# A change to a kernel

A Trainium2 kernel in raw Bass for eight cores. Each change is traced through the code before it is run; then its result is given, and at the end why.

## The inputs

From the reference program:

~~~python
D_MODEL = 1024
BATCH = 1
SEQ = 256
DEPTH = 1
PLE_DIM = 256
MOBA_HEADS = 8
MOBA_HEAD_DIM = 64
MOBA_BLOCK = 256
MOBA_TOPK = 3
MOBA_Q_CHUNK = 32
ROPE_THETA = 500000.0
PARTIAL_ROT = MOBA_HEAD_DIM // 4
MOBA_W = MOBA_HEADS * MOBA_HEAD_DIM
MLA_HEADS = 8
MLA_Q_LORA = 512
MLA_KV_LORA = 256
MLA_NOPE = 64
MLA_ROPE = 32
MLA_V = 64
MLA_QK = MLA_NOPE + MLA_ROPE
MLA_ROPE_THETA = 10000.0
ATTN_Q_BLOCK = 128
PEER_HEADS = 8
PEER_N_KEYS = 128
PEER_N_EXPERTS = PEER_N_KEYS * PEER_N_KEYS
PEER_KEY_DIM = 256
PEER_TOPK = 16
PEER_TOKEN_CHUNK = 128
N_BRANCH = 2
IN_SPLITS = [MOBA_W, 2 * MOBA_W, 3 * MOBA_W, 3 * MOBA_W + MLA_Q_LORA,
             3 * MOBA_W + MLA_Q_LORA + MLA_KV_LORA,
             3 * MOBA_W + MLA_Q_LORA + MLA_KV_LORA + MLA_ROPE,
             3 * MOBA_W + MLA_Q_LORA + MLA_KV_LORA + MLA_ROPE + D_MODEL]
IN_COLS = 3 * MOBA_W + MLA_Q_LORA + MLA_KV_LORA + MLA_ROPE + N_BRANCH * D_MODEL
DEEPNORM_ALPHA = (2.0 * DEPTH) ** 0.25
NEG_INF = -1e30
def setup_inputs(seed: int = 0) -> dict:
    key = jax.random.key(seed)
    ks = jax.random.split(key, 24)
    f32 = jnp.float32
    L, D = DEPTH, D_MODEL
    def nrm(k, shape, scale):
        return jax.random.normal(k, shape, f32) * scale
    return {
        "x": nrm(ks[0], (BATCH, SEQ, D), 1.0),
        "p": nrm(ks[1], (DEPTH, BATCH, SEQ, PLE_DIM), 1.0),
        "w_in": nrm(ks[2], (L, D, IN_COLS), D ** -0.5),
        "b_gates": nrm(ks[3], (L, N_BRANCH, D), 0.02),
        "mla_q_norm": 1.0 + nrm(ks[4], (L, MLA_Q_LORA), 0.02),
        "w_q_up": nrm(ks[5], (L, MLA_Q_LORA, MLA_HEADS * MLA_QK), MLA_Q_LORA ** -0.5),
        "mla_kv_norm": 1.0 + nrm(ks[6], (L, MLA_KV_LORA), 0.02),
        "w_kv_up": nrm(ks[7], (L, MLA_KV_LORA, MLA_HEADS * (MLA_NOPE + MLA_V)), MLA_KV_LORA ** -0.5),
        "w_branch_moba": nrm(ks[8], (L, MOBA_W, D), MOBA_W ** -0.5),
        "w_branch_mla": nrm(ks[9], (L, MLA_HEADS * MLA_V, D), (MLA_HEADS * MLA_V) ** -0.5),
        "w_out": nrm(ks[10], (L, D, D), D ** -0.5 * DEEPNORM_BETA),
        "ln1_g": 1.0 + nrm(ks[11], (L, D), 0.02),
        "ln1_b": nrm(ks[12], (L, D), 0.02),
        "peer_w_q": nrm(ks[13], (L, D, PEER_HEADS * PEER_KEY_DIM), D ** -0.5),
        "peer_sub_keys": nrm(ks[14], (L, PEER_HEADS, 2, PEER_N_KEYS, PEER_KEY_DIM // 2), (PEER_KEY_DIM // 2) ** -0.5),
        "peer_u": nrm(ks[15], (L, PEER_N_EXPERTS, D), D ** -0.5),
        "peer_v": nrm(ks[16], (L, PEER_N_EXPERTS, D), DEEPNORM_BETA),
        "w_ple_proj": nrm(ks[17], (L, PLE_DIM, D), PLE_DIM ** -0.5 * DEEPNORM_BETA),
        "w_ple_gate": nrm(ks[18], (L, D, D), D ** -0.5),
        "b_ple_gate": nrm(ks[19], (L, D), 0.02),
        "ln2_g": 1.0 + nrm(ks[20], (L, D), 0.02),
        "ln2_b": nrm(ks[21], (L, D), 0.02),
    }
def setup_inputs(seed=0):
    import zlib
    import numpy as np
    out = dict(_drawn_inputs(seed))
    spreads = {}
    factors = {'b_gates': 8.0,
     'mla_q_norm': 7.383,
     'mla_kv_norm': 5.68,
     'b_ple_gate': 30.446,
     'ln2_g': 8.792,
     'ln2_b': 8.126}
    for name, (base, spread) in spreads.items():
        noise = np.random.default_rng([zlib.crc32(name.encode()), seed]).standard_normal(out[name].shape)
        drawn = base * np.exp(spread * noise) if base else spread * noise
        out[name] = __import__('jax').numpy.asarray(drawn.astype(out[name].dtype))
    for name, factor in factors.items():
        out[name] = (out[name] * factor).astype(out[name].dtype)
    return out
~~~

## The kernel

This version passes the check below. Parts that the changes do not touch are left out, as marked.

~~~python
from contextlib import ExitStack
import numpy as np
import concourse.bass as bass
from concourse import mybir
CORES = 8
P = 128
D = 1024
T = 256
NT = T // P
KD = D // P
TC = T // CORES
Q = P // TC
DQ = D // Q
KQ = DQ // P
H = 8
DH = 64
ROT = DH // 4
QLORA, KVLORA, ROPE = 512, 256, 32
DQK = DH + ROPE
W = H * DH
Q0, K0, V0, CQ0, CKV0 = 0, W, 2 * W, 3 * W, 3 * W + QLORA
GATE0 = CKV0 + KVLORA + ROPE
CKR = KVLORA + ROPE
KL, KK, KW = QLORA // P, KVLORA // P, W // P
PH, NK, DKH, TK = 8, 128, 128, 16
HP = 2 * PH
HQ = HP // Q
PLE = 256
KP = PLE // P
EXPERTS = NK * NK
GATHERS = PH * TK // Q
SLOTS = 8
LATE = 2
EXPERTS_FROM = (0, TK // 2, TK)
PLE_EARLY = 3
WE = 4
HALVES = 2
HC = DQ // HALVES
PROJ_BANKS = (2, 6)
ROUTE_BANKS = ((4, 5, 6), (0, 1, 3))
ALPHA = 2.0 ** 0.25
LN_EPS, RMS_EPS = 1e-5, 1e-6
NEG = -1e30
LOWEST = -3.0e38
# ... lines 45 to 47 left out
ALU = mybir.AluOpType
ACT = mybir.ActivationFunctionType
AX_X = mybir.AxisListType.X
M_ID, M_TOK, M_IOTA, M_COLS = 0, P, P + TC, P + TC + TK
HEAD = KD * (T + CKR)
C_POS, C_ROPE = 0, 1
ROPE_W = ROT + ROPE
OWN = NT
C_QN = C_ROPE + (NT + 1) * ROPE_W
C_KVN = C_QN + KL
C_P = C_KVN + KK
C_COLS = C_P + KP * TC
R_GATE, R_LN1, R_PLE, R_LN2 = 0, 2, 4, 5
ROWS = 7
R_POS, R_SEL = ROWS * DQ, ROWS * DQ + T
ROW_CHUNKS = R_SEL // 512
KB = 1024
class Steps:
    def __init__(self, sem):
        self.sem = sem
        self.n = 0
    def done(self, ins):
        ins.then_inc(self.sem, 1)
        self.n += 1
    def wait(self, eng):
        eng.wait_ge(self.sem, self.n)
def memory(nc):
    m = {}
    base = -(-nc.sbuf_base // 32) * 32
    def put(name, shape, off, dt=F32):
        m[name] = nc.alloc_sbuf_tensor_at(name, shape, dt, offset=base + off)
        return off + -(-int(np.prod(shape[1:])) * 4 // 32) * 32
    a, b, c, d = 0, 32 * KB, 64 * KB, 84 * KB
    o = put("w_k", [P, KD, W], a)
    o = put("w_v", [P, KD, W], o)
    assert o <= b
    put("w_br", [P, 2 * KW, D], a)
    put("pwq1", [P, KD, D], a)
    o = put("w_q", [P, KD, W], b)
    o = put("w_cq", [P, KD, QLORA], o)
    assert o <= c
    put("w_gate1", [P, KD, D], b)
    put("pwq0", [P, KD, D], b)
    o = put("w_q_up", [P, KL, H * DQK], c)
    o = put("w_kv_up", [P, KK, 2 * W], o)
    assert o <= d
    o = put("subk", [P, HP, NK], c)
    put("w_ple_proj", [P, HALVES * KP, Q * HC], o)
    put("w_gate0", [P, KD, D], d)
    put("w_out", [P, KD, D], d)
    put("w_ple_gate", [P, KD, D], d)
    for s in range(SLOTS):
        half = SLOTS // 2
        put(f"uv{s}", [P, 2 * D], (b if s < half else a) + s % half * 2 * D * 4)
    o = put("made", [P, M_COLS], d + 32 * KB)
    o = put("steps", [P, P], o, I32)
    o = put("turns", [P, TC], o, I32)
    o = put("count", [P, TK], o, I32)
    o = put("rows", [P, ROWS, DQ], o)
    o = put("mask", [P, T], o)
    o = put("x_own", [P, DQ], o)
# ... lines 109 to 166 left out
    o = put("yT", [P, 2, P], o)
    o = put("sig", [P, 2, DQ], o)
    o = put("mergedT", [P, KQ, P], o)
    o = put("z", [P, DQ], o)
    o = put("h", [P, DQ], o)
    o = put("hT", [P, KQ, P], o)
    assert base + o <= nc.sbuf_usable_end, (base + o, nc.sbuf_usable_end)
    head = m["head"][:, 0:HEAD].rearrange("p (k d) -> p k d", k=KD)
    m["xT"], m["w_ckv"], m["consts"] = head[:, :, 0:T], head[:, :, T:T + CKR], m["head"][:, HEAD:HEAD + C_COLS]
    return m
WIDE = ("w_k", "w_q", "w_v", "w_cq", "w_gate0", "w_gate1", "w_br", "w_out", "pwq0", "pwq1")
BLOCKS = ("w_ple_gate", "w_ple_proj")
GAP = 1024
HEAD_PARTS = (0, HEAD // 2, HEAD + C_COLS)
PIECES = {"head": 2, "rows4": 1, "w_k": 2, "w_q": 1, "w_v": 2, "w_cq": 1, "w_kv_up": 1, "w_q_up": 1,
          "w_gate0": 1, "w_gate1": 1, "w_br": 2, "w_out": 4, "subk": 1, "pwq0": 4, "pwq1": 4, "w_ple_gate": KD,
          "w_ple_proj": HALVES * KP}
SIGNALS = (
    "rows_full rows_ready x_own_full x_own_ready ckv_full k_full q_full cq_full cq_mean_full v_full ckvT_full krT_full kT_full qT_full cqT_full qup_full knT_full "
    "vm_full gate_full qmT_full scores_full probsT_full y_full yT_full branch_full mergedT_full mix_full mean_full "
    "var_full hT_full hrep_full pq_full pqT_full sims_full proj_full rT_full logits_full mean2_full var2_full "
    "ckv_squared cq_squared k_copied q_copied cq_copied krT_ready kT_ready qz_ready v_ready knT_ready vm_ready "
    "qm_split sig_ready probs_ready probsT_ready yT_ready mergedT_ready hT_ready hrep_ready pq_ready pqT_ready "
    "ckv_root cq_root std_ready std2_ready centred bias2_ready gate_exp gelu_ready ple_sig rT_even rT_odd "
    "zeroed steps_made consts_made ckv_ready k_roped q_roped ckvT_ready cqT_ready qm_roped nmax_ready gate_biased y_ready merged_ready "
    "mean_part var_part h_ready experts_ready gate_in dot_ready diag_ready r_ready mean2_part var2_part out_ready "
    "late_experts_ready out_written values_done dve_step").split()
def rope(nc, dve, dv, src, dst, tmp, table, heads, rot, done):
    half = rot // 2
    cos = table[:, 0:half].unsqueeze(1).to_broadcast([P, heads, half])
    sin = table[:, half:rot].unsqueeze(1).to_broadcast([P, heads, half])
    a, b = (tmp[:, i, 0:heads * rot].rearrange("p (h d) -> p h d", d=rot) for i in range(2))
    for part in (slice(0, half), slice(half, rot)):
        dv.done(nc.vector.tensor_tensor(a[:, :, part], src[:, :, part], cos, ALU.mult))
    dv.done(nc.vector.scalar_tensor_tensor(out=b[:, :, 0:half], in0=src[:, :, half:rot], scalar=-1.0, in1=sin, op0=ALU.mult,
                                           op1=ALU.mult))
    dv.done(nc.vector.tensor_tensor(b[:, :, half:rot], src[:, :, 0:half], sin, ALU.mult))
    dv.wait(dve)
    done.done(nc.vector.tensor_tensor(dst, a, b, ALU.add))
    done.wait(dve)
def program(nc, io):
# ... lines 208 to 211 left out
    pT = m["consts"][:, C_P:C_P + KP * TC].rearrange("p (k t) -> p k t", k=KP)
    rows, small = m["rows"], m["small"]
    ss, rs = small[:, 0:NT], small[:, NT:2 * NT]
    cq_ss, cq_rs = small[:, 4:5], small[:, 5:6]
# ... lines 216 to 220 left out
    with ExitStack() as ctx:
        ps = [ctx.enter_context(nc.psum_tensor(f"bank{b}", [P, 512], F32)) for b in range(8)]
        s = {n: ctx.enter_context(nc.semaphore(n)) for n in SIGNALS}
        loaded = {n: [ctx.enter_context(nc.semaphore(f"{n}_piece{i}_in")) for i in range(count)] for n, count in PIECES.items()}
        v_in = [ctx.enter_context(nc.semaphore(f"late_v{i}_in")) for i in range(LATE)]
        uv_in = [ctx.enter_context(nc.semaphore(f"uv_slot{i}_in")) for i in range(SLOTS)]
        block = ctx.enter_context(nc.Block())
        def tile(bank, c, a, b):
            return ps[bank][c * TC:(c + 1) * TC, a:b]
        def cut(x, c):
            return x[:, c * TC:(c + 1) * TC]
        def arrived(eng, name, k=0):
            steps = m[name].shape[1] // PIECES[name]
            if k % steps == 0:
                eng.wait_ge(loaded[name][k // steps], 16)
        @block.sync
        def _(sp):
            def load(name, pieces=None):
                steps = m[name].shape[1] // PIECES[name]
                for i in range(PIECES[name]) if pieces is None else pieces:
                    k = slice(i * steps, (i + 1) * steps)
                    sp.dma_start(m[name][:, k], io[name][:, k]).then_inc(loaded[name][i], 16)
            for i in range(PIECES["head"]):
                part = slice(HEAD_PARTS[i], HEAD_PARTS[i + 1])
                sp.dma_start(m["head"][:, part], io["head"][:, part]).then_inc(loaded["head"][i], 16)
            for name in ("rows4", "w_k", "w_q", "w_cq", "w_v", "w_kv_up", "w_q_up", "w_gate0"):
                load(name)
            sp.wait_ge(s["cq_full"], 1)
            load("w_gate1")
            sp.wait_ge(s["v_full"], 1)
            load("w_br")
            sp.wait_ge(s["gate_full"], 1)
            load("w_out")
            sp.wait_ge(s["gate_full"], 2)
            load("pwq0")
            sp.wait_ge(s["qup_full"], 1)
            sp.wait_ge(s["vm_full"], NT)
            load("subk")
            sp.wait_ge(s["branch_full"], 2)
            load("pwq1")
            sp.wait_ge(s["mix_full"], 1)
            load("w_ple_gate", range(PLE_EARLY))
            sp.wait_ge(s["out_ready"], 1)
            sp.dma_start(io["out"], m["y_out"][:]).then_inc(s["out_written"], 16)
            sp.wait_ge(s["out_written"], 16)
        @block.gpsimd
        def _(pool):
            def gather(dst, table, index, arrived):
                pool.indirect_dma_start(out=dst, out_offset=None, in_=table, in_offset=bass.IndirectOffsetOnAxis(ap=index, axis=0)
                                        ).then_inc(arrived, 16)
            nc.gpsimd.iota(m["steps"][:], pattern=[[-1, P]], base=0, channel_multiplier=1)
            nc.gpsimd.iota(m["count"][:], pattern=[[1, TK]], base=0, channel_multiplier=0).then_inc(s["steps_made"], 1)
            for g in range(GATHERS - LATE):
                if g in EXPERTS_FROM:
                    pool.wait_ge(s["experts_ready"], EXPERTS_FROM.index(g) + 1)
                if g >= SLOTS:
                    pool.wait_ge(s["values_done"], g - SLOTS + 1)
                else:
                    pool.wait_ge(s["pq_full"], g // (SLOTS // 2) + 1)
                gather(m[f"uv{g % SLOTS}"][:], io["uv"], m["expert"][:, g:g + 1], uv_in[g % SLOTS])
            halves = io["uv"].rearrange("e (w d) -> (e w) d", w=2)
            pool.wait_ge(s["late_experts_ready"], 1)
            for w in range(2):
                for i in range(LATE):
                    g = GATHERS - LATE + i
                    pool.wait_ge(s["values_done"], g - SLOTS + 1)
                    gather(m[f"uv{g % SLOTS}"][:, w * D:(w + 1) * D], halves, m["half_row"][:, w, i:i + 1],
                           (uv_in[g % SLOTS], v_in[i])[w])
            for k in range(PLE_EARLY, KD):
                pool.dma_start(m["w_ple_gate"][:, k], io["w_ple_gate"][:, k]).then_inc(loaded["w_ple_gate"][k], 16)
            for k in range(HALVES * KP):
                pool.dma_start(m["w_ple_proj"][:, k], io["w_ple_proj"][:, k]).then_inc(loaded["w_ple_proj"][k], 16)
        @block.tensor
        def _(pe):
            def all_tokens(name, bank, full):
                cols = m[name].shape[2]
                for k in range(KD):
                    arrived(pe, name, k)
                    for n in range(NT):
                        last = nc.tensor.matmul(ps[bank + n][:, 0:cols], m["xT"][:, k, n * P:(n + 1) * P],
                                                m[name][:, k, :], start=(k == 0), stop=(k == KD - 1))
                last.then_inc(full, 1)
            def quartered(bank, at, cols, stationary, name, first=True, begin=0, steps=None):
                steps = m[name].shape[1] if steps is None else steps
                for k in range(steps):
                    arrived(pe, name, begin + k)
                    for c in range(Q):
                        last = nc.tensor.matmul(tile(bank, c, at, at + cols), stationary(k),
                                                m[name][:, begin + k, c * cols:(c + 1) * cols],
                                                start=(first and k == 0), stop=(k == steps - 1))
                return last
            def turn(bank, at, x, width=P):
                return nc.tensor.transpose(ps[bank][0:width, at:at + P], x, ident)
            own = lambda k: m["xT"][:, k, 0:TC]
            of = lambda x: lambda k: cut(m[x][:, k % KQ, :], k // KQ)
            for k in range(KD):
                if k % (KD // PIECES["head"]) == 0:
                    pe.wait_ge(loaded["head"][k // (KD // PIECES["head"])], 16)
                for n in range(NT):
                    last = nc.tensor.matmul(ps[n][:, 0:CKR], m["xT"][:, k, n * P:(n + 1) * P], m["w_ckv"][:, k, :],
                                            start=(k == 0), stop=(k == KD - 1))
            last.then_inc(s["ckv_full"], 1)
            arrived(pe, "rows4")
            for i in range(ROW_CHUNKS):
                nc.tensor.matmul(ps[4 + i][:, :], m["rows4"][:, R_SEL:R_SEL + P], m["rows4"][:, i * 512:(i + 1) * 512],
                                 start=True, stop=True).then_inc(s["rows_full"], 1)
            all_tokens("w_k", 2, s["k_full"])
            pe.wait_ge(s["consts_made"], 1)
            for k in range(KD):
                c, i = divmod(k, KQ)
                last = nc.tensor.matmul(tile(7, c, i * P, (i + 1) * P), own(k), ident, start=True, stop=True)
            last.then_inc(s["x_own_full"], 1)
            pe.wait_ge(s["ckv_ready"], NT)
            for k in range(KK):
                for n in range(NT):
                    last = turn(0, (k * NT + n) * P, m["ckv"][:, n, k * P:(k + 1) * P])
            last.then_inc(s["ckvT_full"], 1)
            for n in range(NT):
                last = turn(1, n * P, m["ckv"][:, n, KVLORA:CKR], ROPE)
            last.then_inc(s["krT_full"], 1)
            quartered(6, 0, P, own, "w_q").then_inc(s["q_full"], 1)
            pe.wait_ge(s["x_own_ready"], 1)
            quartered(7, 0, P, own, "w_cq").then_inc(s["cq_full"], 1)
            for n in range(NT):
                pe.wait_ge(s["k_roped"], n + 1)
                for c in range(KW):
                    last = turn(2 + n, c * P, m["k"][:, n, c * P:(c + 1) * P])
                last.then_inc(s["kT_full"], 1)
            pe.wait_ge(s["cq_copied"], 1)
            turn(7, P, m["cq"][:]).then_inc(s["cqT_full"], 1)
            pe.wait_ge(s["q_roped"], 1)
            turn(6, P, m["q"][:]).then_inc(s["qT_full"], 1)
            all_tokens("w_v", 4, s["v_full"])
            pe.wait_ge(s["kT_ready"], NT)
            pe.wait_ge(s["cq_squared"], 1)
            nc.tensor.matmul(ps[3][:, 0:1], m["avg"][:], cq_ss, start=True, stop=True).then_inc(s["cq_mean_full"], 1)
            arrived(pe, "w_kv_up")
            pe.wait_ge(s["ckvT_ready"], 1)
            pe.wait_ge(s["krT_ready"], 1)
            for c in range(KW):
                for k in range(KK):
                    last = nc.tensor.matmul(ps[c // 2][:, c % 2 * T:(c % 2 + 1) * T],
                                            m["w_kv_up"][:, k, c * P:(c + 1) * P], m["ckvT"][:, k, :],
                                            start=(k == 0), stop=(k == KK - 1))
                if c % 2:
                    last.then_inc(s["knT_full"], 1)
            pe.wait_ge(s["cq_root"], 1)
            for n in range(NT):
                for k in range(KK):
                    last = nc.tensor.matmul(ps[2 + n][:, 0:W], m["ckvT"][:, k, n * P:(n + 1) * P],
                                            m["w_kv_up"][:, k, W:2 * W], start=(k == 0), stop=(k == KK - 1))
                last.then_inc(s["vm_full"], 1)
            pe.wait_ge(s["cqT_ready"], 1)
            quartered(7, 2 * P, 2 * DQK, lambda k: cut(m["cqT"], k), "w_q_up").then_inc(s["qup_full"], 1)
            pe.wait_ge(s["qz_ready"], 1)
            pe.wait_ge(s["v_ready"], NT)
            for e in range(2):
                for c in range(Q):
                    last = nc.tensor.matmul(tile(4, c, e * T, (e + 1) * T), cut(m["qz"][:, e, :], c), m["kT"][:, c, :],
                                            start=True, stop=True)
            last.then_inc(s["scores_full"], 1)
            pe.wait_ge(s["vm_ready"], NT)
            quartered(2, 0, DQ, own, "w_gate0").then_inc(s["gate_full"], 1)
            pe.wait_ge(s["qm_roped"], 2)
            turn(7, 0, m["qm"][:, 0:P])
            for e in range(2):
                last = turn(7, (1 + e) * P, m["qm"][:, P + e * ROPE:P + (e + 1) * ROPE], ROPE)
            last.then_inc(s["qmT_full"], 1)
            pe.wait_ge(s["qm_split"], 1)
            pe.wait_ge(s["knT_ready"], 2)
            for e in range(2):
                for c in range(Q):
                    nc.tensor.matmul(tile(5, c, e * T, (e + 1) * T), cut(m["qnz"][:, e, :], c), m["knT"][:, c, :],
                                     start=True, stop=False)
                    last = nc.tensor.matmul(tile(5, c, e * T, (e + 1) * T), cut(m["qrT"][:, e, :], c), m["krT"][:],
                                            start=False, stop=True)
            last.then_inc(s["scores_full"], 1)
            for b in range(2):
                pe.wait_ge(s["probs_ready"], 2 * b + 2)
                for e in range(2):
                    for n in range(NT):
                        last = turn(6 + b, (e * NT + n) * P, m["probs"][:, 2 * b + e, n * P:(n + 1) * P])
                last.then_inc(s["probsT_full"], 1)
            quartered(3, 0, DQ, own, "w_gate1").then_inc(s["gate_full"], 1)
            for b, values in enumerate(("v", "vm")):
                pe.wait_ge(s["probsT_ready"], b + 1)
                for e in range(2):
                    for n in range(NT):
                        for c in range(Q):
                            h = 2 * c + e
                            last = nc.tensor.matmul(tile(b, c, e * DH, (e + 1) * DH), cut(m["probsT"][:, 2 * b + e, n, :], c),
                                                    m[values][:, n, h * DH:(h + 1) * DH], start=(n == 0), stop=(n == NT - 1))
                last.then_inc(s["y_full"], 1)
            for b in range(2):
                pe.wait_ge(s["y_ready"], 2 * b + 2)
                turn(b, P, m["y"][:, b, :]).then_inc(s["yT_full"], 1)
            for b in range(2):
                pe.wait_ge(s["yT_ready"], b + 1)
                quartered(4 + b, 0, DQ, lambda k: cut(m["yT"][:, b, :], k), "w_br", begin=b * KW, steps=KW).then_inc(s["branch_full"], 1)
            pe.wait_ge(s["merged_ready"], 1)
            for i in range(KQ):
                last = turn(6, i * P, m["z"][:, i * P:(i + 1) * P])
            last.then_inc(s["mergedT_full"], 1)
            pe.wait_ge(s["mergedT_ready"], 1)
            quartered(7, 0, DQ, of("mergedT"), "w_out").then_inc(s["mix_full"], 1)
            pe.wait_ge(s["mean_part"], 1)
            nc.tensor.matmul(ps[0][:, 0:1], m["avg"][:], sums[:, 0:1], start=True, stop=True).then_inc(s["mean_full"], 1)
            pe.wait_ge(s["var_part"], 1)
            nc.tensor.matmul(ps[0][:, 2:3], m["avg"][:], squares[:, 0:1], start=True, stop=True).then_inc(s["var_full"], 1)
            pe.wait_ge(s["h_ready"], 1)
            for i in range(KQ):
                last = turn(1, i * P, m["h"][:, i * P:(i + 1) * P])
            last.then_inc(s["hT_full"], 1)
            def repeat(c):
                nc.tensor.matmul(ps[(2, 7)[c // 2]][:, c % 2 * DQ:(c % 2 + 1) * DQ], m["select"][:, c].rearrange("p j t -> p (j t)"),
                                 m["h"][:], start=True, stop=True).then_inc(s["hrep_full"], 1)
            repeat(0)
            pe.wait_ge(s["hT_ready"], 1)
            for e, (pq, turned, sims) in enumerate(ROUTE_BANKS):
                quartered(pq, 0, 2 * DKH, of("hT"), f"pwq{e}").then_inc(s["pq_full"], 1)
                pe.wait_ge(s["pq_ready"], e + 1)
                for i in range(2):
# ... lines 443 to 448 left out
                for i in range(2):
                    for c in range(Q):
                        last = nc.tensor.matmul(tile(sims, c, i * NK, (i + 1) * NK), cut(m["pqT"][:, 2 * e + i, :], c),
                                                m["subk"][:, HQ * c + 2 * e + i, :], start=True, stop=True)
                last.then_inc(s["sims_full"], 1)
                if e == 0:
                    repeat(2)
                    repeat(3)
            for c in range(Q):
                nc.tensor.matmul(tile(4, c, 0, DQ), cut(ident, c), rows[:, R_PLE, :], start=True, stop=False)
            for g in range(GATHERS):
                pe.wait_ge(s["diag_ready"], g + 1)
# ... lines 461 to 471 left out
            pe.wait_ge(s["rT_odd"], 1)
            quartered(4, 0, DQ, of("rT"), "w_ple_gate", first=False).then_inc(s["logits_full"], 1)
            for i in range(HALVES):
                for k in range(KP):
# ... lines 476 to 481 left out
            for i in range(HALVES):
                first, final = i == 0, i == HALVES - 1
                pe.wait_ge(s["mean2_part"], i + 1)
                mean = nc.tensor.matmul(ps[0][:, 0:1], m["avg"][:], sums2[:, i:i + 1], start=first, stop=final)
                if final:
                    mean.then_inc(s["mean2_full"], 1)
                pe.wait_ge(s["var2_part"], i + 1)
                square = nc.tensor.matmul(ps[3][:, 0:1], m["avg"][:], squares2[:, i:i + 1], start=first, stop=final)
            square.then_inc(s["var2_full"], 1)
        @block.scalar
        def _(act):
            def copy(dst, src):
                return nc.scalar.activation(dst, src, ACT.Copy)
            def spread(i, z, centred, var_part, var_full, std_ready):
                nc.scalar.activation(warm[:, 0:1], ident[:, 0:1], ACT.Sqrt)
                act.wait_ge(centred, 1)
                nc.scalar.activation(m["squared"][:], z, ACT.Square, accum_out=squares[:, i:i + 1]).then_inc(var_part, 1)
                act.wait_ge(var_full, 1)
                nc.scalar.activation(root[:, i:i + 1], ps[0][:, 2:3], ACT.Sqrt, bias=ln_eps).then_inc(std_ready, 1)
            act.wait_ge(s["ckv_full"], 1)
            for n in range(NT):
                nc.scalar.activation(m["sig"][:, n, :], ps[n][:, 0:KVLORA], ACT.Square,
                                     accum_out=ss[:, n:n + 1]).then_inc(s["ckv_squared"], 1)
            act.wait_ge(s["zeroed"], 1)
            act.wait_ge(s["ckv_squared"], NT)
            nc.scalar.activation(rs, ss, ACT.Sqrt, bias=rms_eps, scale=1.0 / KVLORA).then_inc(s["ckv_root"], 1)
            for i in range(ROW_CHUNKS):
                act.wait_ge(s["rows_full"], i + 1)
                chunk = rows[:].rearrange("p r d -> p (r d)")[:, i * 512:min((i + 1) * 512, ROWS * DQ)]
                copy(chunk, ps[4 + i][:, 0:chunk.shape[1]]).then_inc(s["rows_ready"], 1)
            act.wait_ge(s["k_full"], 1)
# ... lines 513 to 528 left out
            for e in range(2):
                r = slice(e * DH, (e + 1) * DH)
                last = copy(m["qz"][r, e, :], ps[6][r, P:2 * P])
            last.then_inc(s["qz_ready"], 1)
            act.wait_ge(s["v_full"], 1)
            for n in range(NT):
# ... lines 535 to 540 left out
            for n in range(NT):
                act.wait_ge(s["vm_full"], n + 1)
                copy(m["vm"][:, n, :], ps[2 + n][:, 0:W]).then_inc(s["vm_ready"], 1)
            act.wait_ge(s["qmT_full"], 1)
            for e in range(2):
# ... lines 546 to 558 left out
            for b in range(2):
                act.wait_ge(s["gate_biased"], b + 1)
                nc.scalar.activation(m["sig"][:, b, :], m["sig"][:, b, :], ACT.Sigmoid).then_inc(s["sig_ready"], 1)
            act.wait_ge(s["mergedT_full"], 1)
            copy(m["mergedT"][:].rearrange("p i t -> p (i t)"), ps[6][:, 0:DQ]).then_inc(s["mergedT_ready"], 1)
# ... lines 564 to 597 left out
        def _(dve):
            dv = Steps(s["dve_step"])
            ckv_ready, k_roped, q_roped, qm_roped = (Steps(x) for x in (s["ckv_ready"], s["k_roped"], s["q_roped"], s["qm_roped"]))
            def table(which, rot):
                o = C_ROPE + which * ROPE_W + (0 if rot == ROT else ROT)
                return m["consts"][:, o:o + rot]
            def scale_and_shift(i, z, gain, std_ready, out, done):
                dv.done(nc.vector.tensor_tensor(out, z, rows[:, gain, :], ALU.mult))
                dve.wait_ge(std_ready, 1)
                dv.done(nc.vector.reciprocal(root[:, i:i + 1], root[:, i:i + 1]))
                dv.wait(dve)
                nc.vector.scalar_tensor_tensor(out=out, in0=out, scalar=root[:, i:i + 1], in1=rows[:, gain + 1, :],
                                               op0=ALU.mult, op1=ALU.add).then_inc(done, 1)
            nc.vector.memset(rms_eps, RMS_EPS)
            nc.vector.memset(ln_eps, LN_EPS)
# ... lines 613 to 615 left out
            dve.wait_ge(s["steps_made"], 1)
            dv.done(nc.vector.tensor_scalar(ident, m["steps"][:], 0, None, ALU.is_equal))
            dv.done(nc.vector.tensor_copy(iota16, m["count"][:]))
            dv.done(nc.vector.tensor_scalar(m["turns"][:], m["steps"][:, 0:TC], TC - 1, None, ALU.bitwise_and))
            dv.wait(dve)
            dv.done(nc.vector.tensor_scalar(tok, m["turns"][:], 0, None, ALU.is_equal))
            dv.wait(dve)
            nc.vector.tensor_copy(m["select"][:], ident.rearrange("p (c t) -> p c t", c=Q).unsqueeze(2).to_broadcast([P, Q, Q, TC]))
            nc.vector.tensor_scalar(m["avg"][:].rearrange("p (j t) -> p j t", j=Q), tok.unsqueeze(1).to_broadcast([P, Q, TC]),
                                    1.0 / D, None, ALU.mult)
            dve.wait_ge(loaded["head"][1], 16)
            dve.wait_ge(s["rows_ready"], ROW_CHUNKS)
# ... lines 628 to 632 left out
            for n in range(NT):
                dv.done(nc.vector.tensor_scalar(m["ckv"][:, n, 0:KVLORA], ps[n][:, 0:KVLORA], rs[:, n:n + 1], None, ALU.mult))
                rope(nc, dve, dv, ps[n][:, KVLORA:CKR].unsqueeze(1), m["ckv"][:, n, KVLORA:CKR].unsqueeze(1), m["rope_tmp"],
                     table(n, ROPE), 1, ROPE, ckv_ready)
# ... lines 637 to 639 left out
                rope(nc, dve, dv, x, x, m["rope_tmp"], table(n, ROT), H, ROT, k_roped)
            dve.wait_ge(s["ckvT_full"], 1)
            nc.vector.tensor_tensor(m["ckvT"][:], ps[0][:, :].rearrange("p (k t) -> p k t", t=T),
                                    m["consts"][:, C_KVN:C_KVN + KK].unsqueeze(2).to_broadcast([P, KK, T]),
                                    ALU.mult).then_inc(s["ckvT_ready"], 1)
            dve.wait_ge(s["q_copied"], 1)
            x = m["q"][:].rearrange("p (h d) -> p h d", d=DH)[:, :, 0:ROT]
            rope(nc, dve, dv, x, x, m["rope_tmp"], table(OWN, ROT), 2, ROT, q_roped)
            dve.wait_ge(s["cq_root"], 1)
            dv.done(nc.vector.reciprocal(cq_rs, cq_rs))
            dve.wait_ge(s["cqT_full"], 1)
            nc.vector.tensor_tensor(m["cqT"][:].rearrange("p (c t) -> p c t", c=Q),
                                    ps[7][:, P:2 * P].rearrange("p (c t) -> p c t", c=Q),
                                    m["consts"][:, C_QN:C_QN + KL].unsqueeze(2).to_broadcast([P, KL, TC]),
                                    ALU.mult).then_inc(s["cqT_ready"], 1)
            dv.wait(dve)
            dve.wait_ge(s["qup_full"], 1)
            qm_roped.done(nc.vector.tensor_scalar(m["qm"][:], ps[7][:, 2 * P:2 * P + 2 * DQK], cq_rs, None, ALU.mult))
            qm_roped.wait(dve)
            x = m["qm"][:, P:2 * DQK].rearrange("p (e d) -> p e d", e=2)
            rope(nc, dve, dv, x, x, m["rope_tmp"], table(OWN, ROPE), 2, ROPE, qm_roped)
            for i in range(4):
                b, e = divmod(i, 2)
                dve.wait_ge(s["scores_full"], b + 1)
                dv.done(nc.vector.tensor_tensor_reduce(
                    out=m["probs"][:, i, :], in0=ps[4 + b][:, e * T:(e + 1) * T], in1=m["mask"][:],
                    scale=(DH ** -0.5, DQK ** -0.5)[b], scalar=LOWEST, op0=ALU.add, op1=ALU.max, accum_out=mx[:, i:i + 1]))
                dv.wait(dve)
                nc.vector.tensor_scalar(nmx[:, i:i + 1], mx[:, i:i + 1], -1.0, None, ALU.mult).then_inc(s["nmax_ready"], 1)
            dve.wait_ge(s["gate_full"], 1)
            nc.vector.tensor_tensor(m["sig"][:, 0, :], ps[2][:, 0:DQ], rows[:, R_GATE, :], ALU.add).then_inc(s["gate_biased"], 1)
            dve.wait_ge(s["probs_ready"], 4)
            dv.done(nc.vector.reciprocal(rden, den))
            dv.wait(dve)
            for b in range(2):
                dve.wait_ge(s["y_full"], b + 1)
                for e in range(2):
                    i = 2 * b + e
                    nc.vector.tensor_scalar(m["y"][:, b, e * DH:(e + 1) * DH], ps[b][:, e * DH:(e + 1) * DH],
                                            rden[:, i:i + 1], None, ALU.mult).then_inc(s["y_ready"], 1)
            dve.wait_ge(s["gate_full"], 2)
            nc.vector.tensor_tensor(m["sig"][:, 1, :], ps[3][:, 0:DQ], rows[:, R_GATE + 1, :], ALU.add).then_inc(s["gate_biased"], 1)
            for b in range(2):
                dve.wait_ge(s["sig_ready"], b + 1)
                dve.wait_ge(s["branch_full"], b + 1)
                dv.done(nc.vector.tensor_tensor(m["sig"][:, b, :], ps[4 + b][:, 0:DQ], m["sig"][:, b, :], ALU.mult))
            dv.wait(dve)
            nc.vector.tensor_tensor(m["z"][:], m["sig"][:, 0, :], m["sig"][:, 1, :], ALU.add).then_inc(s["merged_ready"], 1)
            dve.wait_ge(s["mix_full"], 1)
            nc.vector.scalar_tensor_tensor(out=m["z"][:], in0=m["x_own"][:], scalar=ALPHA, in1=ps[7][:, 0:DQ], op0=ALU.mult,
                                           op1=ALU.add, accum_out=sums[:, 0:1]).then_inc(s["mean_part"], 1)
            dve.wait_ge(s["mean_full"], 1)
            nc.vector.tensor_scalar(m["z"][:], m["z"][:], ps[0][:, 0:1], None, ALU.subtract).then_inc(s["centred"], 1)
            dve.wait_ge(s["centred"], 1)
            scale_and_shift(0, m["z"][:], R_LN1, s["std_ready"], m["h"][:], s["h_ready"])
# ... lines 695 to 708 left out
            def name_experts(e, lo, hi):
                n, these = hi - lo, slice(lo, hi)
                dv.done(nc.vector.tensor_scalar(m["bab"][:, e, 0, these], m["bpos"][:, e, these], 4, None, ALU.logical_shift_right))
                dv.done(nc.vector.tensor_scalar(m["bab"][:, e, 1, these], m["bpos"][:, e, these], TK - 1, None, ALU.bitwise_and))
                dv.wait(dve)
                dv.done(nc.vector.tensor_copy(m["babf"][:, e, :, these], m["bab"][:, e, :, these]))
# ... lines 715 to 721 left out
                dv.wait(dve)
                dv.done(nc.vector.tensor_reduce(m["key"][:, e, :, these], eq, AX_X, ALU.add))
                dv.wait(dve)
                nc.vector.scalar_tensor_tensor(out=m["expert"][:, e * TK + lo:e * TK + hi], in0=m["key"][:, e, 0, these],
                                               scalar=float(NK), in1=m["key"][:, e, 1, these], op0=ALU.mult,
                                               op1=ALU.add).then_inc(s["experts_ready"], 1)
            for e in range(2):
                dve.wait_ge(s["sims_full"], e + 1)
# ... lines 730 to 734 left out
                dv.done(nc.vector.tensor_tensor(m["cand"][:, e, :].rearrange("p (a b) -> p a b", a=TK),
                                                m["topv"][:, 2 * e, :].unsqueeze(2).to_broadcast(grid),
                                                m["topv"][:, 2 * e + 1, :].unsqueeze(1).to_broadcast(grid), ALU.add))
                dv.wait(dve)
                cand, cand2, best, bpos = m["cand"][:, e, :], m["cand2"][:, e, :], m["best"][:, e, :], m["bpos"][:, e, :]
# ... lines 740 to 754 left out
            dv.done(nc.vector.scalar_tensor_tensor(out=m["expert_last"][:], in0=m["key"][:, 1, 0, last], scalar=float(NK),
                                                   in1=m["key"][:, 1, 1, last], op0=ALU.mult, op1=ALU.add))
            dv.wait(dve)
            dv.done(nc.vector.tensor_scalar(m["half_row"][:, 0, :], m["expert_last"][:], 2.0, None, ALU.mult))
            nc.vector.tensor_scalar(m["half_row"][:, 1, :], m["expert_last"][:], 2.0, 1.0, ALU.mult,
                                    ALU.add).then_inc(s["late_experts_ready"], 1)
            nc.vector.tensor_scalar(nbest, m["best"][:, :, 0], -1.0, None, ALU.mult).then_inc(s["gate_in"], 1)
            dve.wait_ge(s["gate_exp"], 1)
            dv.done(nc.vector.reciprocal(inverse, total))
            dv.wait(dve)
            for e in range(2):
                dv.done(nc.vector.tensor_scalar(m["gates"][:, e * TK:(e + 1) * TK], m["ex"][:, e, :], inverse[:, e:e + 1],
                                                None, ALU.mult))
            dv.wait(dve)
            def diagonal(g):
                dve.wait_ge(s["gelu_ready"], g + 1)
                if g >= WE:
                    dve.wait_ge(s["values_done"], g - WE + 1)
                nc.vector.tensor_scalar(m["w_diag"][:, g % WE, :], tok, m["act_gelu"][:, g:g + 1], m["gates"][:, g:g + 1],
                                        ALU.mult, ALU.mult).then_inc(s["diag_ready"], 1)
# ... lines 775 to 786 left out
            nc.vector.scalar_tensor_tensor(out=m["r"][:], in0=m["h"][:], scalar=ALPHA, in1=ps[7][:, 0:DQ],
                                           op0=ALU.mult, op1=ALU.add).then_inc(s["r_ready"], 1)
            dve.wait_ge(s["rT_full"], 2)
            nc.vector.tensor_copy(m["rT"][:, 1, :], ps[5][:, 0:P]).then_inc(s["rT_odd"], 1)
            dve.wait_ge(s["ple_sig"], 1)
            dve.wait_ge(s["r_ready"], 1)
            for i in range(HALVES):
# ... lines 794 to 797 left out
                nc.vector.scalar_tensor_tensor(out=m["z2"][:, half], in0=m["z2"][:, half], scalar=1.0, in1=m["r"][:, half],
                                               op0=ALU.mult, op1=ALU.add, accum_out=sums2[:, i:i + 1]).then_inc(s["mean2_part"], 1)
            dve.wait_ge(s["mean2_full"], 1)
            dv.done(nc.vector.tensor_scalar(mean_neg, ps[0][:, 0:1], -1.0, None, ALU.mult))
            dv.wait(dve)
            nc.vector.scalar_tensor_tensor(out=var_bias, in0=ps[0][:, 0:1], scalar=mean_neg, in1=ln_eps, op0=ALU.mult,
                                           op1=ALU.add).then_inc(s["bias2_ready"], 1)
            dve.wait_ge(s["mean2_part"], HALVES)
            dv.done(nc.vector.scalar_tensor_tensor(out=m["y_out"][:], in0=m["z2"][:], scalar=ps[0][:, 0:1], in1=rows[:, R_LN2, :],
                                                   op0=ALU.subtract, op1=ALU.mult))
            dve.wait_ge(s["std2_ready"], 1)
            dv.done(nc.vector.reciprocal(root[:, 1:2], root[:, 1:2]))
            dv.wait(dve)
            nc.vector.scalar_tensor_tensor(out=m["y_out"][:], in0=m["y_out"][:], scalar=root[:, 1:2], in1=rows[:, R_LN2 + 1, :],
                                           op0=ALU.mult, op1=ALU.add).then_inc(s["out_ready"], 1)
def token_order(core):
    return np.roll(np.arange(T), -core * TC)
def constants(core):
    c = np.zeros((P, C_P), np.float32)
    order = token_order(core)
    own = np.tile(order[:TC], Q)
    c[:, C_POS] = own
    for n, pos in enumerate([order[:P], order[P:], own]):
        o = C_ROPE + n * ROPE_W
        for rot, theta in ((ROT, 500000.0), (ROPE, 10000.0)):
            inv = np.power(np.float32(theta), -np.arange(0, rot, 2, dtype=np.float32) / np.float32(rot))
            ang = pos.astype(np.float32)[:, None] * inv[None, :].astype(np.float32)
            cos, sin = np.cos(ang), np.sin(ang)
            c[:, o:o + rot] = np.concatenate([cos, sin], axis=1)
            o += rot
    return c
def kernel(**inputs):
# ... lines 830 to 832 left out
    def tall(w):
        return w.reshape(-1, P, w.shape[1]).transpose(1, 0, 2)
# ... lines 835 to 837 left out
    kv_up = i["w_kv_up"][0].reshape(KVLORA, H, 2, DH).transpose(0, 2, 1, 3)
    pwq = tall(i["peer_w_q"][0]).reshape(P, KD, Q, 2, 2 * DKH)
    ple_proj = tall(i["w_ple_proj"][0]).reshape(P, KP, Q, HALVES, HC).transpose(0, 3, 1, 2, 4)
    row = [i["b_gates"][0][0], i["b_gates"][0][1]] + [i[n][0] for n in ("ln1_g", "ln1_b", "b_ple_gate", "ln2_g", "ln2_b")]
# ... lines 842 to 859 left out
    rows = np.stack(row).reshape(ROWS, Q, DQ).transpose(1, 0, 2).reshape(Q, ROWS * DQ)
# ... lines 861 to 869 left out
    for core in range(CORES):
# ... lines 871 to 874 left out
        own = {"head": np.concatenate([head, const, tall(i["p"][0, 0][t].T).reshape(P, KP * TC)], axis=1),
               "rows4": np.concatenate([rows, np.tile(token_order(core).astype(np.float32), (Q, 1)), groups], axis=1)}
# ... lines 877 to 879 left out
    for name, a in feeds[0].items():
# ... lines 881 to 883 left out
        ap = nc.dram_tensor(name, a.shape, mybir.dt.from_np(a.dtype), kind="ExternalInput").ap()
# ... lines 885 to 889 left out
    io["out"] = nc.dram_tensor("out_dram", (P, DQ), F32, kind="ExternalOutput").ap()
# ... lines 891 to 895 left out
~~~

## The check

Each version is built for the chip and then run in the instruction-level simulator with its race detector on. The run must end, and the outputs must be finite and agree with the reference within bounds. A version can fail by a data race, a semaphore race, a deadlock, NaN or inf, wrong values, a read of memory that it has not written, or a refusal by the build. The simulator fills memory that was never written with NaN and refuses most reads of bytes that still belong to an earlier tile.

## Change 1, to the kernel above

~~~diff
--- before.py
+++ after.py
@@ -251,11 +251,11 @@
             load("w_br")
             sp.wait_ge(s["gate_full"], 1)
             load("w_out")
-            sp.wait_ge(s["gate_full"], 2)
-            load("pwq0")
             sp.wait_ge(s["qup_full"], 1)
             sp.wait_ge(s["vm_full"], NT)
             load("subk")
+            sp.wait_ge(s["gate_full"], 2)
+            load("pwq0")
             sp.wait_ge(s["branch_full"], 2)
             load("pwq1")
             sp.wait_ge(s["mix_full"], 1)
@@ -300,14 +300,14 @@
                         last = nc.tensor.matmul(ps[bank + n][:, 0:cols], m["xT"][:, k, n * P:(n + 1) * P],
                                                 m[name][:, k, :], start=(k == 0), stop=(k == KD - 1))
                 last.then_inc(full, 1)
-            def quartered(bank, at, cols, stationary, name, first=True, begin=0, steps=None):
+            def quartered(bank, at, cols, stationary, name, first=True, begin=0, steps=None, final=True):
                 steps = m[name].shape[1] if steps is None else steps
                 for k in range(steps):
                     arrived(pe, name, begin + k)
                     for c in range(Q):
                         last = nc.tensor.matmul(tile(bank, c, at, at + cols), stationary(k),
                                                 m[name][:, begin + k, c * cols:(c + 1) * cols],
-                                                start=(first and k == 0), stop=(k == steps - 1))
+                                                start=(first and k == 0), stop=(final and k == steps - 1))
                 return last
             def turn(bank, at, x, width=P):
                 return nc.tensor.transpose(ps[bank][0:width, at:at + P], x, ident)
@@ -351,6 +351,8 @@
             pe.wait_ge(s["q_roped"], 1)
             turn(6, P, m["q"][:]).then_inc(s["qT_full"], 1)
             all_tokens("w_v", 4, s["v_full"])
+            pe.wait_ge(s["qz_ready"], 1)
+            quartered(6, 2 * P, DQ, own, "w_gate0").then_inc(s["gate_full"], 1)
             pe.wait_ge(s["kT_ready"], NT)
             pe.wait_ge(s["cq_squared"], 1)
             nc.tensor.matmul(ps[3][:, 0:1], m["avg"][:], cq_ss, start=True, stop=True).then_inc(s["cq_mean_full"], 1)
@@ -379,13 +381,13 @@
                     last = nc.tensor.matmul(tile(4, c, e * T, (e + 1) * T), cut(m["qz"][:, e, :], c), m["kT"][:, c, :],
                                             start=True, stop=True)
             last.then_inc(s["scores_full"], 1)
-            pe.wait_ge(s["vm_ready"], NT)
-            quartered(2, 0, DQ, own, "w_gate0").then_inc(s["gate_full"], 1)
             pe.wait_ge(s["qm_roped"], 2)
             turn(7, 0, m["qm"][:, 0:P])
             for e in range(2):
                 last = turn(7, (1 + e) * P, m["qm"][:, P + e * ROPE:P + (e + 1) * ROPE], ROPE)
             last.then_inc(s["qmT_full"], 1)
+            pe.wait_ge(s["vm_ready"], NT)
+            quartered(3, 0, DQ, own, "w_gate1", steps=KD // 2, final=False)
             pe.wait_ge(s["qm_split"], 1)
             pe.wait_ge(s["knT_ready"], 2)
             for e in range(2):
@@ -395,13 +397,15 @@
                     last = nc.tensor.matmul(tile(5, c, e * T, (e + 1) * T), cut(m["qrT"][:, e, :], c), m["krT"][:],
                                             start=False, stop=True)
             last.then_inc(s["scores_full"], 1)
+            quartered(3, 0, DQ, lambda k: own(KD // 2 + k), "w_gate1", first=False, begin=KD // 2,
+                      steps=KD // 2).then_inc(s["gate_full"], 1)
+            pe.wait_ge(s["gate_biased"], 1)
             for b in range(2):
                 pe.wait_ge(s["probs_ready"], 2 * b + 2)
                 for e in range(2):
                     for n in range(NT):
                         last = turn(6 + b, (e * NT + n) * P, m["probs"][:, 2 * b + e, n * P:(n + 1) * P])
                 last.then_inc(s["probsT_full"], 1)
-            quartered(3, 0, DQ, own, "w_gate1").then_inc(s["gate_full"], 1)
             for b, values in enumerate(("v", "vm")):
                 pe.wait_ge(s["probsT_ready"], b + 1)
                 for e in range(2):
@@ -658,6 +662,8 @@
             qm_roped.wait(dve)
             x = m["qm"][:, P:2 * DQK].rearrange("p (e d) -> p e d", e=2)
             rope(nc, dve, dv, x, x, m["rope_tmp"], table(OWN, ROPE), 2, ROPE, qm_roped)
+            dve.wait_ge(s["gate_full"], 1)
+            nc.vector.tensor_tensor(m["sig"][:, 0, :], ps[6][:, 2 * P:2 * P + DQ], rows[:, R_GATE, :], ALU.add).then_inc(s["gate_biased"], 1)
             for i in range(4):
                 b, e = divmod(i, 2)
                 dve.wait_ge(s["scores_full"], b + 1)
@@ -666,8 +672,6 @@
                     scale=(DH ** -0.5, DQK ** -0.5)[b], scalar=LOWEST, op0=ALU.add, op1=ALU.max, accum_out=mx[:, i:i + 1]))
                 dv.wait(dve)
                 nc.vector.tensor_scalar(nmx[:, i:i + 1], mx[:, i:i + 1], -1.0, None, ALU.mult).then_inc(s["nmax_ready"], 1)
-            dve.wait_ge(s["gate_full"], 1)
-            nc.vector.tensor_tensor(m["sig"][:, 0, :], ps[2][:, 0:DQ], rows[:, R_GATE, :], ALU.add).then_inc(s["gate_biased"], 1)
             dve.wait_ge(s["probs_ready"], 4)
             dv.done(nc.vector.reciprocal(rden, den))
             dv.wait(dve)
~~~

### Trace

1. The diff, hunk by hunk.
 - Sync: `load("subk")`, with its `qup_full` and `vm_full` waits, moves ahead of the `gate_full` 2 wait and `load("pwq0")`.
 - `quartered` gains `final=True`, used only in `stop`.
 - PE: after `w_v`, a wait on `qz_ready`, then gate 0 goes to bank 6 columns 256:512 with `gate_full` +1.
 - PE: gate 0 in bank 2 is removed. The `vm_ready` wait moves behind the `qmT_full` turns, followed by k 0..3 of gate 1 in bank 3.
 - PE: after the second scores, k 4..7 of gate 1 with `gate_full` +1, then a wait on `gate_biased` 1. The old gate 1 after the probs turns goes.
 - DVE: the gate 0 bias add moves ahead of the score loop and reads `ps[6][:, 256:512]`.

2. Sync and SBUF regions. `subk` starts at c, over `w_q_up` and `w_kv_up`. Its guards are still `qup_full` 1 and `vm_full` 2, and the PE reads of `w_kv_up` for `knT` precede those for `vm`. MATMULs complete in program order on TensorE, so all reads are covered. `pwq0` and `w_gate1` both sit at b, and `sp.wait_ge(s["gate_full"], 2)` still stands before the load. `w_out` over `w_gate0` at d waits for `gate_full` 1, whose increment rides on the last gate 0 matmul (k=7, c=3). The regions stay protected.

3. Can the sync reorder form a cycle? `w_gate1` is issued after `cq_full`, ahead of every moved wait. `w_br` needs `v_full`, signalled before the new gate 0. `qup_full` and `vm_full` come before the first half of gate 1. `w_gate0` is loaded in the opening list with no wait. No load that PE needs for gate 1 sits behind `gate_full`.

4. Bank 6 before gate 0. Its contents are q at columns 0:128 and qT at 128:256. Does `start=True` at k=0 harm them? It clears bits over the bank in each written quadrant, not data; c=0..3 write partitions 0, 32, 64, 96 onward, one quadrant each, so no open group loses its bits. Readers: q is copied out before `q_roped`, which PE waited for before the turn. qT is read by `copy(m["qz"][r, e, :], ps[6][r, P:2 * P])`, two copies on the strict-FIFO ScalarE queue, with the increment on the last. `pe.wait_ge(s["qz_ready"], 1)` precedes the write, so neither the data nor the bank is contested.

5. Does that new wait deadlock? ScalarE reaches qz after lines 513 to 528, which are left out. PE has already issued `k_full`, `q_full`, `cq_full`, `krT_full`, `kT_full`, `cqT_full`, `qT_full` and `v_full`. What it now withholds until `qz_ready` includes `cq_mean_full`, `knT_full`, `vm_full` and `qup_full`. If the hidden part before qz waited for `cq_mean_full`, the two engines would lock. The place of the `cq_root` activation is not printed. The `v_full` wait printed after qz, with a six-line gap (535 to 540) before the `vm` copies, leaves room for it there, and `cq_mean_full` is produced only after `w_v`. The printed lines show no cycle; this remains the open point.

6. Reading gate 0. Bank 6 columns 256:512 are 256 fp32, equal to `DQ`, ending at byte 2048 of the bank. The DVE add has one PSUM input and one SBUF input, both from partition 0, which is legal. `dve.wait_ge(s["gate_full"], 1)` stands before it. The next PE write to bank 6 is `turn(6 + b, ...)` with b=0, and `pe.wait_ge(s["gate_biased"], 1)` stands before that. The transposes would overwrite columns 0:512, so an order is needed, and that wait gives one. The second `gate_biased` increment follows `y_full` 2, later in PE order, so it cannot satisfy this wait.

7. Does DVE's earlier gate wait stall PE? DVE reaches it after `qm_roped` 2, having needed `cq_root`, `cqT_full` and `qup_full`. PE issued `gate_full` 1 before all of the last chain. PE's own wait on `gate_biased` depends only on that add, not on the scores loop. ScalarE's probs need `nmax_ready`, produced from `scores_full` 1 and 2, both issued earlier than the `probs_ready` waits. No loop forms here.

8. `m["sig"][:, 0, :]` is written earlier. Who else touches it? ScalarE uses it as the dump of the first ckv square, `ckv_squared` 1. DVE has since waited on `cq_root`, a ScalarE product behind `cq_mean_full`, which PE sends after `cq_squared`. The ckv squares were already awaited by ScalarE before `ckv_root`. A hidden cq square into the same scratch would also be covered by `cq_squared`. The visible reader, the Sigmoid, waits `gate_biased` 1. `rows` is complete through `rows_ready` 4. The address neighbours of `sig` are partly left out, but `yT` and `mergedT` follow on in sequence.

9. Bank 3 for gate 1. Earlier tenants are kT, the `cq_ss` mean and `vm` n=1. `pe.wait_ge(s["vm_ready"], NT)` moved but precedes the first half; the turns it skipped over touch bank 7 only and have `qm_roped` 2 in front. The mean was read before `cq_root`, awaited before `vm`.

10. The split group. First call: k=0..3, `start` true at k=0, `stop` never. Second: `first=False`, begin=4, so at its k=0 the stationary is `own(4)` and the moving slice is row 4; at k=3, `own(7)` and row 7 with stop true. `arrived` has steps 8, so the wait occurs at k=0 only, on the single piece. Between the halves PE writes bank 5 alone, whose `start=True` clears bank 5. Bits in bank 3 survive in every quadrant, and nothing reads bank 3 meanwhile. The sum has 8 terms, each once.

11. After gate 1. DVE reads `ps[3][:, 0:DQ]` after `gate_full` 2. The next printed bank 3 user is the route, beyond `h_ready`. Bank 2 no longer holds gate 0; its next writer is `repeat(0)`, and the vm copy from it was awaited. The y matmuls use banks 0 and 1, whose knT copies PE awaited with `knT_ready` 2. Bank 5 scores write over the v bank after `v_ready`, unchanged.

12. Weighing. The riskiest new access is gate 0 in bank 6, closed on one side by `qz_ready` and on the other by `gate_biased` 1. The only unresolved danger is a hidden ScalarE wait before qz, which would be a deadlock, and the visible layout points away from it. Forecast: the version passes.

Verdict before the run: it passes the check (chance of passing: 88 in 100).

### Result

The version passed the check. It also gave the right result on a Trainium2 chip.

## Why change 1 passed

A near version failed with a data race:

~~~text
PsumBankConflict: PSUM bank conflict (core 0): PE WRITE(bank6) and the earlier Activation READ(bank6) both use PSUM bank 6, partitions 0-31, and nothing orders them: the earlier instruction is Activation instruction #17 and engine PE is only synchronized with Activation instructions through #14.
Prior Instruction I-1137 : ACT Activation wait:S[qT_full]>=1 out=[dt.float32@qz_117_set:[[256, 64], [1, 128]]] in=[dt.float32@bank6_set+128:[[512, 64], [1, 128]], 0, 1, 0] func=ActivationFunctionType.Copy 
[cut]
~~~

From that version to this one:

~~~diff
--- before.py
+++ after.py
@@ -352,4 +352,5 @@
             turn(6, P, m["q"][:]).then_inc(s["qT_full"], 1)
             all_tokens("w_v", 4, s["v_full"])
+            pe.wait_ge(s["qz_ready"], 1)
             quartered(6, 2 * P, DQ, own, "w_gate0").then_inc(s["gate_full"], 1)
             pe.wait_ge(s["kT_ready"], NT)
~~~

The tightest place is gate 0's new home, `quartered(6, 2 * P, DQ, own, "w_gate0")`. It writes columns 256:512 of bank 6 while qT lies in columns 128:256 of the same bank. The columns are disjoint, but the Trainium skill's PSUM page says that two engines collide on a shared bank and quadrant whatever the address.

ScalarE reads qT in two copies, `copy(m["qz"][r, e, :], ps[6][r, P:2 * P])`, and only the last adds to `qz_ready`. `pe.wait_ge(s["qz_ready"], 1)` therefore puts both copies before gate 0's first matmul. ScalarE's queue is strict FIFO.

The near version lacks only that wait. Its message names this pair: a PE write to bank 6 against Activation instruction I-1137, which waited for `qT_full` and reads `bank6_set+128` on 64 partitions into `qz`. PE was synchronized only through Activation instruction 14, and the read was 17.

On the other side, `pe.wait_ge(s["gate_biased"], 1)` lets DVE read `ps[6][:, 2 * P:2 * P + DQ]` before `turn(6 + b, ...)` reuses the bank. Removing that wait is not run.

Gate 1's halves keep their bits in bank 3. Between them PE writes only bank 5, and the second half passes `first=False`. The same page limits a clear to its own bank.

The trace in hindsight. The forecast was right. Step 4 decided it: `qz_ready` orders the qT copies before the new write, as the near run confirms.

Step 2, "`subk` starts at c, over `w_q_up` and `w_kv_up`", is false for `w_kv_up`: by the printed shapes `subk` takes 8 KiB per partition from c, inside the 12 KiB of `w_q_up`, and it is `w_ple_proj` that reaches `w_kv_up`. The `vm_full` wait stands before the load all the same.

Step 4, "Its contents are q at columns 0:128 and qT at 128:256", omits the rows chunk that `nc.tensor.matmul(ps[4 + i][:, :], ...)` wrote over all of bank 6 with i=2. ScalarE's copy of that chunk stands before the qz copies in its queue, so `qz_ready` covers it too.

Step 7, "PE issued `gate_full` 1 before all of the last chain", is false for `cqT_full`: `turn(7, P, m["cq"][:])` stands before `all_tokens("w_v", 4, s["v_full"])`, so before gate 0.

Step 8, "`yT` and `mergedT` follow on in sequence", is false: `put("yT", ...)` stands before `put("sig", ...)`; only `mergedT` follows.

Step 9, "Earlier tenants are kT, the `cq_ss` mean and `vm` n=1", omits the `w_k` projection, `all_tokens("w_k", 2, ...)` with n=1.

Steps 5, 8 and 9 rested on left-out ScalarE lines for `cq_root` and the waits before qz. The finished run settles step 5's doubt about a deadlock there.

To carry over. When a matmul output moves into free columns of a PSUM bank in use, check that TensorE waits for the last read of the bank's other columns, and that the next writer of the bank waits for the moved output's reader.
